# A change to a kernel

A Trainium2 kernel in raw Bass. Each change is traced through the code before it is run; then its result is given, and at the end why.

## The inputs

From the reference program:

~~~python
D_MODEL = 1024
BATCH = 1
SEQ = 512
DEPTH = 1
CHUNK = 64
Q_BLOCK = 128
EPS = 1e-6
H_A = 4
DH_A = 64
W_A = H_A * 2 * DH_A
H_B = 8
DH_B = 64
W_B = H_B * DH_B
H_I = 4
D_I = 64
TOPK_MAX = 256
N_MEM = 256
H_X = 4
DH_X = D_MODEL // H_X
N_GROUPS = 4
EXP_PER_GROUP = 8
N_EXPERTS = N_GROUPS * EXP_PER_GROUP
TOP_K_INNER = 2
D_EXPERT = 512
MOE_BLOCK = 256
IN_WIDTHS = (H_A * 2 * DH_A, H_A * 2 * DH_A, H_A * 2 * DH_A, H_B * DH_B, DH_B, DH_B, H_I * D_I, D_I, H_I)
D_IN = sum(IN_WIDTHS)
IN_SPLITS = tuple(sum(IN_WIDTHS[:i + 1]) for i in range(len(IN_WIDTHS) - 1))
kernel_name = "hybrid_diff_dsa_hiermoe_block"
_drawn_inputs = setup_inputs
def setup_inputs(seed: int = 0) -> dict:
    key = jax.random.key(seed)
    ks = jax.random.split(key, 32)
    def nrm(k, shape, scale):
        return jax.random.normal(k, shape, jnp.float32) * scale
    def gain(k, shape):
        return 1.0 + 0.02 * jax.random.normal(k, shape, jnp.float32)
    L, D = DEPTH, D_MODEL
    return {
        "x": nrm(ks[0], (BATCH, SEQ, D), 1.0),
        "mem": nrm(ks[1], (BATCH, N_MEM, D), 1.0),
        "mix_norm": gain(ks[2], (L, D)),
        "w_in": nrm(ks[3], (L, D, D_IN), D ** -0.5),
        "lam_q1": nrm(ks[4], (L, DH_A), 0.1),
        "lam_k1": nrm(ks[5], (L, DH_A), 0.1),
        "lam_q2": nrm(ks[6], (L, DH_A), 0.1),
        "lam_k2": nrm(ks[7], (L, DH_A), 0.1),
        "diff_subln": gain(ks[8], (L, 2 * DH_A)),
        "w_branch_a": nrm(ks[9], (L, W_A, D), W_A ** -0.5),
        "w_branch_b": nrm(ks[10], (L, W_B, D), W_B ** -0.5),
        "w_gate": nrm(ks[11], (L, D, 2 * D), D ** -0.5),
        "b_gate": nrm(ks[12], (L, 2 * D), 0.02),
        "w_out": nrm(ks[13], (L, D, D), D ** -0.5),
        "cross_norm": gain(ks[14], (L, D)),
        "mem_norm": gain(ks[15], (L, D)),
        "w_cq": nrm(ks[16], (L, D, D), D ** -0.5),
        "w_ckv": nrm(ks[17], (L, D, 2 * D), D ** -0.5),
        "w_co": nrm(ks[18], (L, D, D), D ** -0.5),
        "ffn_norm": gain(ks[19], (L, D)),
        "w_group": nrm(ks[20], (L, D, N_GROUPS), D ** -0.5),
        "b_group": nrm(ks[21], (L, N_GROUPS), 0.01),
        "w_router": nrm(ks[22], (L, D, N_EXPERTS), D ** -0.5),
        "b_router": nrm(ks[23], (L, N_EXPERTS), 0.01),
        "w1": nrm(ks[24], (L, N_EXPERTS, D, D_EXPERT), D ** -0.5),
        "w3": nrm(ks[25], (L, N_EXPERTS, D, D_EXPERT), D ** -0.5),
        "w2": nrm(ks[26], (L, N_EXPERTS, D_EXPERT, D), D_EXPERT ** -0.5),
        "final_norm": gain(ks[27], (D,)),
    }
def setup_inputs(seed=0):
    import zlib
    import numpy as np
    out = dict(_drawn_inputs(seed))
    spreads = {}
    factors = {'lam_q2': 2.759,
     'b_gate': 4.429,
     'cross_norm': 6.169,
     'mem_norm': 8.0,
     'b_group': 56.736,
     'b_router': 33.808,
     'final_norm': 9.706,
     'ffn_norm': 8.0}
    for name, (base, spread) in spreads.items():
        noise = np.random.default_rng([zlib.crc32(name.encode()), seed]).standard_normal(out[name].shape)
        drawn = base * np.exp(spread * noise) if base else spread * noise
        out[name] = __import__('jax').numpy.asarray(drawn.astype(out[name].dtype))
    for name, factor in factors.items():
        out[name] = (out[name] * factor).astype(out[name].dtype)
    return out
~~~

## The kernel

This version passes the check below. Parts that the changes do not touch are left out, as marked.

~~~python
# ... lines 1 to 3 stand in the diff
EPS = 1e-6
D = 1024
SEQ = 512
P = 128
KT = D // P
TT = SEQ // P
CHUNK = 64
H_A, DH_A = 4, 64
H_B, DH_B = 8, 64
H_I, D_I = 4, 64
K_SEL = min(256, SEQ // 4)
N_MEM = 256
# ... lines 16 to 19 left out
NE = NG * EPG
DE = 512
BLK = 64
TOPK = 2
# ... lines 24 to 26 left out
NOQ = NQ - NE // 2
# ... lines 28 to 35 left out
def build(nc, x, mem, mix_norm, w_in, lam_q1, lam_k1, lam_q2, lam_k2, diff_subln, w_branch_a, w_branch_b,
# ... lines 37 to 45 left out
    def at(name, shape, dtype, start, offset=0):
        return nc.alloc_sbuf_tensor_at(name, shape, dtype, offset=start + offset)
    KB = 1024
    R_RAW = region(48 * KB)
    R_W = region(32 * KB)
    R_A = region(32 * KB)
    R_B = region(32 * KB)
    R_C = region(41 * KB)
    R_H = region(16 * KB)
    R_S = region(8 * KB - 1200)
    WORK1, DIST, ZERO = R_S, R_S + KB, R_S + 3 * KB
    small_at = [4 * KB]
    WCH = 2048
# ... lines 59 to 62 left out
    E_SLOTS = [R_A, R_RAW + 32 * KB, R_B, R_RAW, R_RAW + 16 * KB, R_W + 16 * KB * CO_PART, R_W + 16 * KB * (1 - CO_PART), R_B + 16 * KB, R_A + 16 * KB]
    NS = len(E_SLOTS)
    eraw = [at(f"eraw{s}", [P, 2 * WCH], f32, a) for s, a in enumerate(E_SLOTS)]
# ... lines 66 to 71 left out
    xf = at("xf", [P, TT, D], f32, R_A, 16 * KB)
# ... lines 73 to 100 left out
    gain_o = at("gain_o", [P, D], f32, R_C, 4 * KB)
    RT = 1988
    rt = at("rt", [P, RT], f32, R_C, 8 * KB)
    NW = 64
# ... lines 105 to 115 left out
    XT = [at(f"XT{b}", [P, KT, P], f32, R_C, (24, 8)[b] * KB) for b in (0, 1)]
    sg = at("sg", [P, DE], f32, R_C, 20 * KB)
    Hs = at("Hs", [P, DE], f32, R_C, 22 * KB)
    HT = at("HT", [P, 4, P], f32, R_C, 28 * KB)
    gg = at("gg", [P, DE], f32, R_C, 30 * KB)
# ... lines 121 to 127 stand in the diff
    gg_o = at("gg_o", [P, 4, BLK], f32, R_C, 21 * KB)
    XTo = at("XTo", [P, KT, BLK], f32, R_C, 24 * KB)
# ... lines 130 to 143 left out
    one_lane = at("one_lane", [P, TOPK * TT, P], bf16, R_C, 34 * KB)
    one_pair = at("one_pair", [P, TOPK * TT, NE // 2], f32, R_C, 36 * KB)
    by_p = at("by_p", [P, TOPK * TT, NE // 2], bf16, R_C, 36 * KB + 512)
    by_tile = at("by_tile", [P, TOPK * TT, NE // 2], bf16, R_C, 36 * KB + 768)
    by_gate = [at(f"by_gate{i}", [P, TOPK * TT, NE // 2], bf16, R_C, 37 * KB + 256 * i) for i in range(3)]
# ... lines 149 to 158 left out
    def small(name, shape, dtype=f32):
# ... lines 160 to 164 left out
        assert small_at[0] <= 8 * KB - 1200, small_at
        return t
# ... lines 167 to 172 stand in the diff
    ones_f = at("ones_f", [P, P], f32, ZERO)
    neglam = small("neglam", [P, 4])
    ss = small("ss", [P, 16])
    rs = small("rs", [P, 16])
    nw = small("nw", [P, 16])
    vv = small("vv", [P, 16])
    sqr = small("sqr", [P, 16])
# ... lines 180 to 183 left out
    g12 = small("g12", [P, TOPK, TT])
    slot_f = small("slot_f", [P, TOPK * TT])
    twice = small("twice", [P, TOPK * TT])
    x_at = small("x_at", [P, NE // 2], i32)
    lane_col = small("lane_col", [P, 1])
    pair_slots = small("pair_slots", [P, NE // 2])
    pair_gates = small("pair_gates", [P, NE // 2])
    gate_part = [small(f"gate_part{i}", [P, TOPK * TT], bf16) for i in range(3)]
    gate_rest = small("gate_rest", [P, TOPK * TT])
    lane = small("lane", [P, P])
# ... lines 194 to 226 left out
    xrows = nc.dram_tensor("xrows", (SEQ, D), f32).ap()
    ps = [nc.alloc_psum_tensor(f"ps{b}", [P, 512], f32) for b in range(8)]
# ... lines 229 to 241 left out
        for half in (0, 1):
# ... lines 243 to 269 left out
    for n, (_, parts) in enumerate(chunks):
# ... lines 271 to 273 left out
        ncol, parts = chunks[n]
# ... lines 275 to 277 left out
    UNITS = A_UNITS + B_UNITS
# ... lines 279 to 394 left out
    use, fills = {}, [0]
    def fill(*key):
        use[key] = (fills[0] % 8, fills[0] // 8)
# ... lines 398 to 402 left out
        elif s in use:
            continue
        elif kind in ("cols", "xT", "mT", "cT", "fm", "vbwi", "vbwiT", "index", "yT", "rank", "x_at", "av"):
# ... lines 406 to 411 left out
        elif s in (("part", 0), ("part", TT - 1)):
# ... lines 413 to 422 left out
        elif kind in ("merge_a", "merge_b"):
            fill("merge", *s[1:], "ab".index(kind[-1]))
        elif kind in ("cscore", "ctr", "cav"):
            for m in (0, 1):
                fill(*s, m)
    bank_uses = [max([n + 1 for b, n in use.values() if b == bank] or [0]) for bank in range(8)]
    sem = nc.alloc_semaphore
# ... lines 430 to 436 stand in the diff
    const_done, keys_copied = sem("const_done"), sem("keys_copied")
    lam_sum, lam_exp = sem("lam_sum"), sem("lam_exp")
    router_scaled, h2_rooted = sem("router_scaled"), sem("h2_rooted")
    n_sum, n_mean, n_root, n_out = (sem(n) for n in ("norm_sum", "norm_mean", "norm_root", "norm_out"))
# ... lines 441 to 450 left out
    blk_loaded, xt_done, xt_kept, e_wused = sem("blk_loaded"), sem("xt_done"), sem("xt_kept"), sem("e_wused")
    sg_done, gg_done, h_done, turned, ht_kept = sem("sg_done"), sem("gg_done"), sem("h_done"), sem("turned"), sem("ht_kept")
    y_half, yh_kept, yl_kept, s_done = sem("y_half"), sem("yh_kept"), sem("yl_kept"), sem("s_done")
    comb_made, comb_added = sem("comb_made"), sem("comb_added")
    over_loaded, over_pe, over_act, over_dve = (sem(f"over_{n}") for n in ("loaded", "pe", "act", "dve"))
    xf_pooled = sem('xf_pooled')
    xf_stored, x_tab, x_found = sem("xf_stored"), sem("x_tab"), sem("x_found")
    diag_made, rows_made, gate_tab, gates_found = sem("diag_made"), sem("rows_made"), sem("gate_tab"), sem("gates_found")
    rows_spread = sem("rows_spread")
    cleared = sem("cleared")
    over_seen, over_clear, over_tab, over_chain = sem("over_seen"), sem("over_clear"), sem("over_tab"), sem("over_chain")
# ... lines 462 to 468 stand in the diff
    for name, tiles in (("x", TT), ("ya", 1), ("mem", MT), ("h1", TT), ("h2", TT), ("out", TT)):
        NORM_NO[name] = roots[0] + 1
        roots[0] += {"x": TT // 2, "h2": TT, "out": TT // 2}.get(name, 1)
        NORMS[name] = tiles
        OUT_UPTO[name] = sum(NORMS.values())
        SUM_UPTO[name] = sum(n for a, n in NORMS.items() if a != "ya")
# ... lines 475 to 480 left out
    halves = [s[1] for s in steps if s[0] == "tm" and s[3] == 0]
# ... lines 482 to 490 left out
        elif n in CH_BR:
# ... lines 492 to 497 left out
    NPAIR = NE // 2
    SEQ_W = []
    for p in range(NPAIR + 1):
        for q, c in ((p, 0), (p, 1), (p - 1, 4), (p - 1, 5), (p, 2), (p, 3)):
            if 0 <= q < NPAIR:
                SEQ_W += [(2 * q, c), (2 * q + 1, c)]
# ... lines 504 to 534 stand in the diff
    def comb_bank(p, j):
# ... lines 536 to 543 stand in the diff
    w2v_last = w2[0].rearrange("e (k p) n -> e p k n", p=P)
    def expert_src(e, c, n):
        v = (w1v, w3v, w2v)[c // 2]
        if c >= 4 and isinstance(e, int) and e // 2 == NPAIR - 1:
            v = w2v_last
        rows = 4 if c < 4 else 2
        k = slice(rows * (c % 2), rows * (c % 2 + n))
        if isinstance(e, int):
            return v[e, :, k]
        return v[bass.ds(e, 1), :, k].rearrange("e p k n -> (e p) k n")
    def row_tile(kk):
# ... lines 555 to 560 stand in the diff
    with block:
        @block.sync
        def _(sp):
            sp.dma_start(crows[0:8, :], mix_norm[0].rearrange("(k p) -> k p", p=P)).then_inc(in_loaded, 16)
# ... lines 565 to 571 left out
            def load_chunk(n):
                if n >= RING:
                    sp.wait_ge(w_lo, n - RING + 1)
                ncol, parts = chunks[n]
# ... lines 576 to 588 stand in the diff
                    sp.wait_ge(bank_full[b], n + 1)
                    sp.dma_start(gain_x[:, :], ffn_norm[0].rearrange("(p k) -> p k", k=KT)).then_inc(gain_loaded, 16)
                    sp.dma_start(gain_o[:, :], final_norm.partition_broadcast(P)).then_inc(gain_loaded, 16)
                    sp.dma_start(wr[:, :, 0:NG], w_group[0].rearrange("(k p) n -> p k n", p=P)).then_inc(gain_loaded, 16)
# ... lines 593 to 607 left out
            for n, places in ((3, (0, 1)), (4, (2,))):
                sp.wait_ge(w_lo, [c for c in range(NCH) if c % RING in places][-1] + 1)
                load_place(n)
            sp.wait_ge(*used_when(CH_CO[1]))
# ... lines 612 to 626 stand in the diff
                with sp.Fori(NE, n_over + NE) as i:
                    e = sp.value_load(over_i[0:1, bass.ds(i - (NE - 1), 1)], min_val=0, max_val=NE - 1)
                    sp.wait_ge(e_wused, len(SEQ_W))
# ... lines 630 to 636 stand in the diff
        @block.gpsimd
        def _(pool):
            links = [0]
            def link(ins):
                links[0] += 1
                ins.then_inc(pool_chain, 1)
                pool.wait_ge(pool_chain, links[0])
# ... lines 644 to 663 left out
            pool.wait_ge(bank_full[b], n + 1)
            link(pool.memset(wr[:, :, NG + NE:], 0.0))
            link(pool.memset(ones[:, :], 2.0))
            link(pool.affine_select(out=tri[:, :], in_=ones[:, :], compare_op=ALU.is_gt, fill=0.0,
# ... lines 668 to 686 stand in the diff
            take_pair(1)
            for p in range(2, NPAIR):
# ... lines 689 to 692 left out
            with pool.If(n_over > 0):
                with pool.Fori(NE, n_over + NE) as i:
                    pool.wait_ge(over_found, i - (NE - 1))
                    pool.sem_inc(over_seen, 1)
                    pool.memset(blk[0:BLK, :], 0.0).then_inc(over_clear, 1)
                    pool.wait_ge(over_clear, i - (NE - 1))
                    pool.sem_inc(over_seen, 1)
# ... lines 700 to 708 stand in the diff
                b, n = use[key]
                act.wait_ge(bank_full[b], n + 1)
# ... lines 711 to 716 left out
            def root(name, c, step=0):
                act.wait_ge(n_mean, NORM_NO[name] + step)
                act.activation(sqr[:, c], vv[:, c], ACT.Sqrt).then_inc(n_root, 1)
            def norm(name):
                src = {"x": xrow, "mem": mrow}.get(name, h)
# ... lines 722 to 742 left out
            for s in steps:
# ... lines 744 to 755 left out
                elif kind == "co":
                    t = s[1]
                    if t == 0:
                        act.activation(sqr[:, 15:16], ident[:, 0:1], ACT.Sqrt)
                        act.wait_ge(const_done, 2)
                        act.activation(odd_b[:, :, :], odd_e[:, :].unsqueeze(1).to_broadcast([P, TT, NE]), ACT.Copy,
                                       scale=0.5 / P).then_inc(odd_spread, 1)
# ... lines 763 to 769 left out
                elif s == ("partout", 0):
                    c = slice(0, P * (TT - 1))
                    act.activation(log_part[:, c], tile_of(*s)[:, c], ACT.Copy).then_inc(freed(*s), 1)
                elif kind == "hx":
# ... lines 774 to 780 stand in the diff
                    act.wait_ge(n_sum, SUM_UPTO["h1"] - TT + t)
                    for n in CH_WO:
                        copied("tm", n, t)
                    act.activation(junk_raw[:, :], h[:, t, :], ACT.Square, accum_out=ss[:, t:t + 1]).then_inc(n_sum, 1)
# ... lines 785 to 940 left out
            def rows_kept(p):
                if p == 0:
                    act.wait_ge(x_halves, 1)
                else:
                    act.wait_ge(xt_done, p + 1)
                if p >= 2:
                    act.wait_ge(e_wused, both_used(p - 2, 3))
# ... lines 948 to 956 stand in the diff
                    act.wait_ge(e_wused, both_used(p - 1, 5))
                act.activation(HT[:, :, :], ps[3][:, :].rearrange("p (f n) -> p f n", n=P), ACT.Copy).then_inc(ht_kept, 1)
# ... lines 959 to 965 left out
            def output(p):
                if p:
                    act.wait_ge(comb_made, NC * p)
                for n in (0, 1):
                    if n == 0:
                        act.wait_ge(y_half, p + 1)
                    else:
# ... lines 973 to 978 stand in the diff
                act.wait_ge(e_wused, both_used(p, 1))
# ... lines 980 to 982 left out
                if p:
# ... lines 984 to 994 stand in the diff
            output(NPAIR - 1)
# ... lines 996 to 1012 left out
            act.activation(sqr[:, 15:16], ident[:, 0:1], ACT.Sqrt)
            for t in range(TT):
# ... lines 1015 to 1024 stand in the diff
            def link(ins):
                links[0] += 1
                ins.then_inc(dve_chain, 1)
                dve.wait_ge(dve_chain, links[0])
# ... lines 1029 to 1037 left out
            def inverse_root(name, n, c, step=0):
                v, r, w = vv[:, c], rs[:, c], nw[:, c]
                if name != "x" and step == 0:
                    dve.wait_ge(n_out, OUT_UPTO[name] - NORMS[name])
                dve.tensor_scalar(v, ss[:, c], 1.0 / n, EPS, ALU.mult, ALU.add).then_inc(n_mean, 1)
                dve.wait_ge(n_root, NORM_NO[name] + step)
                link(dve.reciprocal(r, sqr[:, c]))
                link(dve.tensor_tensor(w, r, r, ALU.mult))
                link(dve.tensor_tensor(w, w, v, ALU.mult))
                link(dve.tensor_scalar(w, w, -0.5, 1.5, ALU.mult, ALU.add))
                link(dve.tensor_tensor(r, r, w, ALU.mult))
# ... lines 1049 to 1273 left out
                p = tile_of("logits", half)
# ... lines 1275 to 1305 left out
            def pair_hots(one_pair, values):
                for v, col in values:
                    if col is None:
                        ins = dve.tensor_scalar(v[:, :, :], one_pair[:, :, :], p_col[:, 0:1], None, ALU.mult)
                    else:
                        ins = dve.tensor_tensor(v[:, :, :], one_pair[:, :, :],
                                                col[:, :].unsqueeze(2).to_broadcast(one_pair.shape), ALU.mult)
                return ins
# ... lines 1314 to 1322 left out
                                   tile_of("rank")[:, 0:TT * NE].unsqueeze(1).to_broadcast(by_choice), ALU.mult))
            link(dve.tensor_reduce(twice[:, :], rank_of[:, :, :], AX.X, ALU.add))
            for k in range(TOPK):
                wide = [P, TT, P]
                c = slice(TT * k, TT * (k + 1))
                dve.tensor_tensor(one_lane[:, c, :], lane2[:, :].unsqueeze(1).to_broadcast(wide),
                                  twice[:, c].unsqueeze(2).to_broadcast(wide), ALU.is_equal).then_inc(x_tab, 1)
            dve.wait_ge(route_exp, 2)
            link(dve.tensor_reduce(r_gsum, r_gexp, AX.X, ALU.add))
            link(dve.scalar_tensor_tensor(r_gsum, r_e2, 1.0, r_gsum, ALU.add, ALU.mult))
# ... lines 1333 to 1338 stand in the diff
                              ALU.subtract).then_inc(freed("rank"), 1)
            copied("rank")
            counts = r_rank[:, TT, :]
            wide = [P, SEQ // BLK - 1, NE]
# ... lines 1343 to 1348 left out
            rank = r_rank[:, 0:TT, :]
# ... lines 1350 to 1353 left out
            oh_k = r_oh2.rearrange("p (k t) e -> p k (t e)", k=TOPK)
            link(dve.scalar_tensor_tensor(oh_k, oh_k, 0.5,
# ... lines 1356 to 1364 stand in the diff
                                       r_iota[:, 0:MAX_OVER].unsqueeze(2).to_broadcast(wide), ALU.is_le))
                link(dve.tensor_reduce(r_list[:, 1:], r_cmp, AX.X, ALU.add))
# ... lines 1367 to 1379 stand in the diff
                    dve.wait_ge(e_wused, both_used(p - 2, 3))
# ... lines 1381 to 1386 stand in the diff
                dve.scalar_tensor_tensor(S[:, :], slot_row[:, 1, :], slots, S[:, :].bitcast(f32),
                                         ALU.is_equal, ALU.add).then_inc(s_done, 1)
# ... lines 1389 to 1402 left out
            def body(p):
# ... lines 1404 to 1409 left out
                if p:
                    add_half(p - 1, 0)
                    if p + 1 < NPAIR:
                        add_half(p - 1, 1)
# ... lines 1414 to 1419 stand in the diff
                                             ALU.mult, ALU.mult).then_inc(h_done, 1)
                else:
                    for half, bank in enumerate(U_BANK):
# ... lines 1423 to 1427 left out
                        dve.scalar_tensor_tensor(Hs[:, c], gg[:, c], pair_gates[:, p:p + 1], ps[bank][:, 0:DE // 2],
                                                 ALU.mult, ALU.mult).then_inc(h_done, 1)
                if p == NPAIR - 1:
                    add_half(p - 1, 1)
                owned(p)
# ... lines 1433 to 1442 stand in the diff
            rest(NPAIR - 1)
            with dve.If(n_over > 0):
# ... lines 1445 to 1452 left out
                wide = [P, TOPK * TT, NOQ]
# ... lines 1454 to 1464 left out
                with dve.Fori(NE, n_over + NE) as i:
# ... lines 1466 to 1485 left out
                    for (t, n), bank in zip(LAST_COMB, LAST_BANK):
                        v = h[:, t, 512 * n:512 * n + 512]
# ... lines 1488 to 1503 stand in the diff
                b, n = use[key]
                if n:
# ... lines 1506 to 1519 left out
            def pair_table(o, one_lane, lanes, values):
                for j in range(TOPK * TT):
                    for v in values:
# ... lines 1523 to 1529 stand in the diff
            for s in steps:
                kind = s[0]
# ... lines 1532 to 1801 left out
                elif kind == "x_at":
                    o = opened(*s)
                    pe.wait_ge(pairs_known, 2)
                    for j in range(TOPK * TT):
                        pe.wait_ge(x_tab, 1 + j // TT)
                        for v in (by_p, by_tile):
# ... lines 1808 to 1848 stand in the diff
                            elif kk == KT - 1 and m:
                                ins.then_inc(u_half, 1)
            def turn_last(half):
                p = NPAIR - 1
                pe.wait_ge(h_done, p + half + 1)
                for ff in (2 * half, 2 * half + 1):
                    ins = pe.transpose(ps[U_BANK[half]][:, P * (ff % 2):P * (ff % 2) + P], Hs[:, hidden_tile(ff, p)], ident[:, :])
                ins.then_inc(turned, 1)
            def turn_hidden(p):
                pe.wait_ge(h_done, p + 1)
                if 0 < p < NPAIR - 1:
                    pe.wait_ge(comb_added, NC * p)
                for ff in range(4):
# ... lines 1862 to 1879 stand in the diff
                        if (n, f) == (1, 1):
                            ins.then_inc(e_wused, 1)
# ... lines 1882 to 1886 left out
            def combine_half(p, half):
                pe.wait_ge(s_done, 2 * p + 2)
                pe.wait_ge(yl_kept, 2 * p + 2)
                for j in range(NC // 2 * half, NC // 2 * (half + 1)):
                    if half and comb_bank(p, j) == COMB_BANK[j]:
                        pe.wait_ge(comb_added, NC * p + j - NC // 2 + 1)
# ... lines 1893 to 1899 stand in the diff
                    up(p, 0, (2, 3))
                    up(p, 1)
# ... lines 1902 to 1929 stand in the diff
                    pe.wait_ge(gg_done, p + 1)
                    combine_half(p - 1, 1)
# ... lines 1932 to 1944 stand in the diff
            n_over = pe.value_load(over_i[0:1, 0:1], min_val=0, max_val=MAX_OVER)
            down(NPAIR - 1, 4)
# ... lines 1947 to 2010 left out
~~~

## The check

Each version is built for the chip and then run in the instruction-level simulator with its race detector on. The run must end, and the outputs must be finite and agree with the reference within bounds. A version can fail by a data race, a semaphore race, a deadlock, NaN or inf, wrong values, a read of memory that it has not written, or a refusal by the build. The simulator fills memory that was never written with NaN and refuses most reads of bytes that still belong to an earlier tile.

## Change 1, to the kernel above

~~~diff
--- before.py
+++ after.py
@@ -1,3 +1,4 @@
+import collections
 import math
 import concourse.bass as bass
 from concourse import mybir
@@ -121,7 +122,8 @@
     Yh = at("Yh", [P, D], f32r, R_C)
     Yl = at("Yl", [P, D], f32r, R_C, 32 * KB)
     S = at("S", [P, SEQ], f32r, R_C, 39 * KB)
-    diag = at("diag", [P, TOPK * TT, P], f32, R_C)
+    diag = [at(f"diag{k}", [P, TT, P], f32, R_C, (38, 22)[k] * KB) for k in range(TOPK)]
+    spare = [at(f"spare{k}", [P, 512], f32, R_C, (28, 32, 0, 2)[k] * KB) for k in range(4)]
     slot_row = at("slot_row", [P, TOPK, SEQ], f32, R_C, 12 * KB)
     junk_t = at("junk_t", [P, D], f32, R_C, 8 * KB)
     sg_o = at("sg_o", [P, 4, BLK], f32, R_C, 20 * KB)
@@ -167,6 +169,7 @@
     work = [None, at("work1", [P, 256], f32, WORK1), at("work2", [P, 384], f32, R_RAW, 44 * KB),
             at("work3", [P, 512], f32, R_RAW, 46 * KB)]
     dist = at("dist", [P, SEQ], f32, DIST)
+    mark = at("mark", [P, 1], f32, WORK1)
     ident = small("ident", [P, P])
     cols = small("cols", [P, 49])
     wi = small("wi", [P, TT, H_I])
@@ -430,7 +433,8 @@
     bank_full = [sem(f"bank_full{b}") for b in range(8)]
     bank_free = [sem(f"bank_free{b}") for b in range(8)]
     raw_loaded = [sem(f"raw_loaded{s}") for s in range(RING)]
-    e_loaded = [sem(f"e_loaded{s}") for s in range(NS)]
+    e_loaded = [[sem(f"e_loaded{s}_{half}") for half in (0, 1)] for s in range(NS)]
+    spare_loaded, rows_used, gather_begun = sem("spare_loaded"), sem("rows_used"), sem("gather_begun")
     w_hi, w_lo, half_used = sem("w_hi"), sem("w_lo"), sem("half_used")
     in_loaded, mem_loaded, h_loaded, gain_loaded = (sem(n) for n in ("in_loaded", "mem_loaded", "h_loaded", "gain_loaded"))
     x_loaded = [sem(f"x_loaded{t}") for t in range(TT)]
@@ -462,7 +466,7 @@
     over_found, over_x, over_link = sem("over_found"), sem("over_x"), sem("over_link")
     over_read = sem("over_read")
     odd_spread, pairs_known, x_halves, x_firsts = (sem(n) for n in ("odd_spread", "pairs_known", "x_halves", "x_firsts"))
-    u_half, out_by_root, out_rooted, out_done = (sem(n) for n in ("u_half", "out_by_root", "out_rooted", "out_done"))
+    u_half, gain_halved, out_done = (sem(n) for n in ("u_half", "gain_halved", "out_done"))
     out_scaled = [sem(f"out_scaled{t}") for t in range(TT)]
     NORMS, SUM_UPTO, OUT_UPTO, NORM_NO = {}, {}, {}, {}
     roots = [0]
@@ -504,31 +508,22 @@
     W_AT = {ec: n for n, ec in enumerate(SEQ_W)}
     def both_used(p, c):
         return W_AT[2 * p + 1, c] + 1
-    HALVED = [(0, 0), (0, 1), (0, 2), (1, 0), (1, 1)] + [(p, m) for p in (NPAIR - 2, NPAIR - 1) for m in range(3)]
-    LOADS, PLACE, LAST_OF = [], {}, {}
-    took = [0]
-    def take_place(parts):
-        slot = took[0] % NS
-        took[0] += 1
-        for e, c, n, start in parts:
-            free_at = max([LAST_OF.get((slot, start + WCH * i), 0) for i in range(n)])
-            LOADS.append((slot, start, e, c, n, free_at))
-        upto = 16 * sum(load[0] == slot for load in LOADS)
-        for e, c, n, start in parts:
-            for i in range(n):
-                PLACE[e, c + i] = slot, start + WCH * i, upto
-        last = max(W_AT[e, c + n - 1] for e, c, n, _ in parts)
-        for i in (0, 1):
-            LAST_OF[slot, WCH * i] = last + 1
-    for e, c in SEQ_W:
-        if e % 2 or c % 2:
+    SPARE_AT = 8
+    FIRST = [n for n in range(2 * NS + 1) if n != SPARE_AT]
+    def place_of(n):
+        at_ = n - (n > SPARE_AT)
+        return at_ // 2 % NS, at_ % 2
+    def free_at(n):
+        before = n - 2 * NS
+        return before if before <= SPARE_AT else before + 1
+    REFILLED = [2 * NS + 1, 2 * NS + 2]
+    PIECES = {n: [slice(0, 2), slice(2, 4)] for n in REFILLED}
+    PLACE, dmas = {}, collections.Counter()
+    for n, ec in enumerate(SEQ_W):
+        if n == SPARE_AT:
             continue
-        if (e // 2, c // 2) in HALVED:
-            for half in (0, 1):
-                take_place([(e, c + half, 1, 0), (e + 1, c + half, 1, WCH)])
-        else:
-            for m in (0, 1):
-                take_place([(e + m, c, 2, 0)])
+        dmas[place_of(n)] += len(PIECES.get(n, (None,)))
+        PLACE[ec] = *place_of(n), 16 * dmas[place_of(n)]
     COMB = [(t, n) for t in range(TT) for n in (0, 1)]
     NC = len(COMB)
     COMB_BANK = [(6, 3, 4, 5)[i % 4] for i in range(NC)]
@@ -536,8 +531,9 @@
         return (6, 3, 7, 1)[j % 4] if p == NPAIR - 2 and j >= NC // 2 else COMB_BANK[j]
     LAST_COMB = [(0, 0), (1, 0), (0, 1), (1, 1), (2, 0), (2, 1), (3, 0), (3, 1)]
     U_BANK = [2, 0]
-    OUT_ACT = 1
     LAST_BANK = [6, 3, 1, 2, 0, 7, 4, 5]
+    IDLE_BANK = [b for b in range(8) if b not in [use[k][0] for k in (("logits", 0), ("logits", 1), ("rank",), ("x_at",))]][0]
+    GATE_BANK = 4 if IDLE_BANK != 4 else 5
     w1v = w1[0].rearrange("e (p k) n -> e p k n", k=8)
     w3v = w3[0].rearrange("e (p k) n -> e p k n", k=8)
     w2v = w2[0].rearrange("e (p k) n -> e p k n", k=4)
@@ -555,6 +551,11 @@
         return slice(kk, D, 8)
     def hidden_tile(ff, p=0):
         return slice(P * ff, P * ff + P) if p == NPAIR - 1 else slice(ff, DE, 4)
+    def unit_rows(e, c, k):
+        if W_AT[e, c] == SPARE_AT:
+            return spare[k][:, :]
+        slot, half, _ = PLACE[e, c]
+        return eraw[slot][:, WCH * half + 512 * k:WCH * half + 512 * k + 512]
     def place_view(slot, start, c, n):
         return eraw[slot][:, start:start + WCH * n].rearrange("p (k n) -> p k n", n=512 if c < 4 else D)
     block = nc.Block()
@@ -576,13 +577,17 @@
                 dst = raw[n % RING][:, 0:chunk_cols(n)].rearrange("p (k n) -> p k n", n=ncol)
                 for src, k0, k1, c0, nc_ in parts:
                     sp.dma_start(dst[:, k0:k1, c0:c0 + nc_], src).then_inc(raw_loaded[n % RING], 16)
-            def load_expert(n):
-                slot, start, e, c, halves, _ = LOADS[n]
-                sp.dma_start(place_view(slot, start, c, halves), expert_src(e, c, halves)).then_inc(e_loaded[slot], 16)
+            def load_unit(n, rows=None):
+                e, c = SEQ_W[n]
+                slot, half = place_of(n)
+                dst, src = place_view(slot, WCH * half, c, 1), expert_src(e, c, 1)
+                if rows is not None:
+                    dst, src = dst[:, rows], src[:, rows]
+                sp.dma_start(dst, src).then_inc(e_loaded[slot][half], 16)
             def load_place(slot):
-                for n in range(2 * slot, 2 * slot + 2):
-                    assert LOADS[n][0] == slot
-                    load_expert(n)
+                for n in FIRST[2 * slot:2 * slot + 2]:
+                    assert place_of(n)[0] == slot
+                    load_unit(n)
             for s in steps:
                 if s == ("norm", "h2"):
                     b, n = use[LAST_CAV]
@@ -612,15 +617,27 @@
             load_place(5)
             b, n = use["tm", CH_CO[1], TT - 1]
             sp.wait_ge(bank_full[b], n + 1)
-            for n in range(6, NS - 1):
-                load_place(n)
-            sp.wait_ge(xf_stored, 8 * TT)
-            sp.wait_ge(xf_pooled, 8 * TT)
-            sp.wait_ge(blk_loaded, 16)
+            load_place(6)
+            sp.wait_ge(n_out, OUT_UPTO["h1"] + TT)
+            load_place(7)
+            b, n = use["logits", 1]
+            sp.wait_ge(bank_full[b], n + 1)
+            e, c = SEQ_W[SPARE_AT]
+            for k in range(4):
+                sp.dma_start(spare[k][:, :], expert_src(e, c, 1)[:, k]).then_inc(spare_loaded, 16)
+            sp.wait_ge(xf_stored, 16 * (TT - 1))
+            sp.wait_ge(xf_pooled, 16)
+            sp.wait_ge(gather_begun, 1)
             load_place(NS - 1)
-            for n in range(2 * NS, len(LOADS)):
-                sp.wait_ge(e_wused, LOADS[n][-1])
-                load_expert(n)
+            sp.wait_ge(rows_used, 2)
+            for n in REFILLED:
+                load_unit(n, PIECES[n][0])
+            for n in REFILLED:
+                sp.wait_ge(e_wused, free_at(n))
+                load_unit(n, PIECES[n][1])
+            for n in range(REFILLED[-1] + 1, len(SEQ_W)):
+                sp.wait_ge(e_wused, free_at(n))
+                load_unit(n)
             sp.wait_ge(slots_done, 1)
             n_over = sp.value_load(over_i[0:1, 0:1], min_val=0, max_val=MAX_OVER)
             with sp.If(n_over > 0):
@@ -630,7 +647,7 @@
                     sp.wait_ge(over_pe, i * 5 - (NE * 5 - 1))
                     for c in range(6):
                         sp.dma_start(place_view(c // 2, WCH * (c % 2), c, 1), expert_src(e, c, 1)).then_inc(over_loaded, 16)
-            for t in (0, 2, 1, 3):
+            for t in range(TT):
                 sp.wait_ge(out_scaled[t], 1)
                 sp.dma_start(out[0, P * t:P * t + P, :], h[:, t, :]).then_inc(out_done, 16)
             sp.wait_ge(out_done, 16 * TT)
@@ -668,19 +685,20 @@
                                     base=0, pattern=[[1, P]], channel_multiplier=-1))
             pool.iota(rt[:, 64:64 + NE], pattern=[[1, NE]], base=0, channel_multiplier=0,
                       allow_small_or_imprecise_dtypes=True).then_inc(const_done, 1)
-            for t in range(1, TT, 2):
-                pool.wait_ge(n_out, OUT_UPTO["h1"] + t + 1)
-                pool.dma_start(xrows[P * t:P * t + P, :], xf[:, t, :]).then_inc(xf_pooled, 16)
+            pool.wait_ge(n_out, OUT_UPTO["h1"] + 2)
+            pool.dma_start(xrows[P:2 * P, :], xf[:, 1, :]).then_inc(xf_pooled, 16)
             def take_pair(p):
                 pool.memset(blk[:, :], 0.0).then_inc(cleared, 1)
                 pool.wait_ge(cleared, p + 1)
                 if p == 0:
-                    pool.wait_ge(xf_stored, 8 * TT)
-                    pool.wait_ge(xf_pooled, 8 * TT)
+                    pool.wait_ge(xf_stored, 16 * (TT - 1))
+                    pool.wait_ge(xf_pooled, 16)
                     pool.wait_ge(x_found, 1)
                 pool.indirect_dma_start(out=blk[:, :], out_offset=None, in_=xrows,
                                         in_offset=bass.IndirectOffsetOnAxis(ap=x_at[:, p:p + 1], axis=0),
                                         bounds_check=SEQ - 1, oob_is_err=False).then_inc(blk_loaded, 16)
+                if p == 0:
+                    pool.memset(mark[:, :], 0.0).then_inc(gather_begun, 1)
             pool.wait_ge(onehots, 1)
             take_pair(0)
             pool.wait_ge(xt_done, 1)
@@ -700,9 +718,6 @@
                     pool.indirect_dma_start(out=blk[0:BLK, :], out_offset=None, in_=xrows,
                                             in_offset=bass.IndirectOffsetOnAxis(ap=cur_i[:, 0:1], axis=0),
                                             bounds_check=SEQ - 1, oob_is_err=False).then_inc(over_x, 16)
-            pool.wait_ge(out_rooted, 2)
-            pool.wait_ge(out_by_root, 1)
-            pool.tensor_tensor(h[:, OUT_ACT, :], h[:, OUT_ACT, :], gain_o[:, :], ALU.mult).then_inc(out_scaled[OUT_ACT], 1)
         @block.scalar
         def _(act):
             def tile_of(*key):
@@ -774,7 +789,7 @@
                     t = s[1]
                     act.wait_ge(h2_rooted, t + 1)
                     act.activation(xf[:, t, :], h[:, t, :], ACT.Copy, scale=rs[:, t:t + 1]).then_inc(n_out, 1)
-                    if t % 2 == 0:
+                    if t != 1:
                         store_row(t)
                 elif kind == "h1sum":
                     t = s[1]
@@ -948,9 +963,10 @@
                 act.wait_ge(gain_loaded, 16 * 6)
                 for k in range(4):
                     ins = act.activation(XT[p % 2][:, k, :], ps[0][:, P * k:P * k + P], ACT.Copy, scale=gain_x[:, k:k + 1])
-                    if p == 0 and k < 3:
+                    if p == 0:
                         ins.then_inc(x_firsts, 1)
-                ins.then_inc(xt_kept, 1)
+                if p:
+                    ins.then_inc(xt_kept, 1)
             def hidden(p):
                 act.wait_ge(turned, p + 1)
                 if p:
@@ -973,6 +989,7 @@
                         act.wait_ge(e_wused, both_used(p, 5))
                     act.activation(Yh[:, 512 * n:512 * n + 512], ps[4 + n][:, :], ACT.Copy).then_inc(yh_kept, 1)
             rows_kept(0)
+            act.activation(gain_o[:, :], gain_o[:, :], ACT.Copy, scale=-0.5).then_inc(gain_halved, 1)
             for p in range(NPAIR):
                 if p:
                     hidden(p - 1)
@@ -984,11 +1001,12 @@
                     output(p - 1)
                 if p == 0:
                     act.wait_ge(slots_done, 1)
+                if p + 1 < NPAIR:
+                    rows_kept(p + 1)
+                if p == 0:
                     for k, bank in enumerate((3, 6)):
                         act.wait_ge(rows_made, k + 1)
                         act.activation(slot_row[:, k, :], ps[bank][:, :], ACT.Copy).then_inc(rows_spread, 1)
-                if p + 1 < NPAIR:
-                    rows_kept(p + 1)
             n_over = act.value_load(over_i[0:1, 0:1], min_val=0, max_val=MAX_OVER)
             last_hidden(0)
             last_hidden(1)
@@ -1015,10 +1033,8 @@
                 act.wait_ge(comb_added, NC * (NPAIR - 1) + LAST_COMB.index((t, 1)) + 1)
                 act.wait_ge(n_sum, SUM_UPTO["h2"] + t)
                 act.activation(junk_t[:, :], h[:, t, :], ACT.Square, accum_out=ss[:, t:t + 1]).then_inc(n_sum, 1)
-                if t % 2 == 1:
-                    root("out", slice(t - 1, t + 1), t // 2)
-            act.wait_ge(out_rooted, 1)
-            act.activation(h[:, OUT_ACT, :], h[:, OUT_ACT, :], ACT.Copy, scale=rs[:, OUT_ACT:OUT_ACT + 1]).then_inc(out_by_root, 1)
+                if t >= 2:
+                    root("out", slice(2 * t - 4, 2 * t - 2), t - 2)
         @block.vector
         def _(dve):
             links = [0]
@@ -1333,6 +1349,13 @@
             link(dve.reciprocal(g12[:, 0, :], r_gsum))
             link(dve.tensor_tensor(g12[:, 1, :], g12[:, 0, :], r_e2, ALU.mult))
             dve.tensor_scalar(x_at[:, :], tile_of("x_at")[:, 0:NE // 2], float(NONE_AT), None, ALU.add).then_inc(x_found, 1)
+            gate_of = g12[:, :, :].rearrange("p k t -> p (k t)")
+            link(dve.tensor_copy(gate_part[0][:, :], gate_of))
+            link(dve.tensor_tensor(gate_rest[:, :], gate_of, gate_part[0][:, :], ALU.subtract))
+            link(dve.tensor_copy(gate_part[1][:, :], gate_rest[:, :]))
+            link(dve.tensor_tensor(gate_rest[:, :], gate_rest[:, :], gate_part[1][:, :], ALU.subtract))
+            link(dve.tensor_copy(gate_part[2][:, :], gate_rest[:, :]))
+            pair_hots(one_pair, list(zip(by_gate, gate_part))).then_inc(gate_tab, 1)
             p = tile_of("rank")[:, 0:(TT + 1) * NE].rearrange("p (t e) -> p t e", e=NE)
             dve.tensor_copy(r_rank[:, TT, :], p[:, TT, :])
             dve.tensor_tensor(r_rank[:, 0:TT, :], p[:, 0:TT, :], odd_e[:, :].unsqueeze(1).to_broadcast([P, TT, NE]),
@@ -1356,9 +1379,10 @@
                                           r_tmp.rearrange("p t e -> p (t e)").unsqueeze(1).to_broadcast([P, TOPK, TT * NE]),
                                           ALU.mult, ALU.mult))
             link(dve.tensor_reduce(slot_f[:, :], r_oh2, AX.X, ALU.add))
-            wide = [P, TOPK * TT, P]
-            dve.tensor_tensor(diag[:, :, :], ident[:, :].unsqueeze(1).to_broadcast(wide),
-                              slot_f[:, :].unsqueeze(2).to_broadcast(wide), ALU.mult).then_inc(diag_made, 1)
+            wide = [P, TT, P]
+            for k in range(TOPK):
+                dve.tensor_tensor(diag[k][:, :, :], ident[:, :].unsqueeze(1).to_broadcast(wide),
+                                  slot_f[:, TT * k:TT * (k + 1)].unsqueeze(2).to_broadcast(wide), ALU.mult).then_inc(diag_made, 1)
             def rest_of_tables():
                 wide = [P, MAX_OVER, NE]
                 link(dve.tensor_tensor(r_cmp, r_end.unsqueeze(1).to_broadcast(wide),
@@ -1367,13 +1391,6 @@
                 link(dve.tensor_scalar(r_list[:, 1:], r_list[:, 1:], float(NE - 1), None, ALU.min))
                 link(dve.tensor_copy(r_list[:, 0:1], r_end[:, NE - 1:NE]))
                 dve.tensor_copy(over_i[:, :], r_list).then_inc(slots_done, 1)
-                gate_of = g12[:, :, :].rearrange("p k t -> p (k t)")
-                link(dve.tensor_copy(gate_part[0][:, :], gate_of))
-                link(dve.tensor_tensor(gate_rest[:, :], gate_of, gate_part[0][:, :], ALU.subtract))
-                link(dve.tensor_copy(gate_part[1][:, :], gate_rest[:, :]))
-                link(dve.tensor_tensor(gate_rest[:, :], gate_rest[:, :], gate_part[1][:, :], ALU.subtract))
-                link(dve.tensor_copy(gate_part[2][:, :], gate_rest[:, :]))
-                pair_hots(one_pair, list(zip(by_gate, gate_part))).then_inc(gate_tab, 1)
             def rows_kept(p):
                 dve.wait_ge(xt_done, p + 1)
                 if p >= 2:
@@ -1381,6 +1398,8 @@
                 dve.tensor_tensor(XT[p % 2][:, 4:8, :], ps[7][:, :].rearrange("p (k n) -> p k n", n=P),
                                   gain_x[:, 4:8].unsqueeze(2).to_broadcast([P, 4, P]), ALU.mult).then_inc(xt_kept, 1)
             def owned(p):
+                if p == 0:
+                    dve.wait_ge(rows_spread, TOPK)
                 slots = pair_slots[:, p:p + 1]
                 dve.tensor_scalar(S[:, :], slot_row[:, 0, :], slots, None, ALU.is_equal).then_inc(s_done, 1)
                 dve.wait_ge(s_done, 2 * p + 1)
@@ -1414,6 +1433,8 @@
                 dve.wait_ge(gg_done, p + 1)
                 if p:
                     dve.wait_ge(turned, p)
+                else:
+                    dve.wait_ge(rows_made, TOPK)
                 if p < NPAIR - 1:
                     dve.wait_ge(e_wused, both_used(p, 3))
                     dve.scalar_tensor_tensor(Hs[:, :], gg[:, :], pair_gates[:, p:p + 1], ps[2][:, :],
@@ -1433,10 +1454,9 @@
             rows_kept(0)
             rest_of_tables()
             dve.wait_ge(gates_found, 1)
-            dve.tensor_copy(pair_gates[:, :], ps[4][:, 0:NE // 2])
-            link(dve.tensor_copy(lane_col[:, :], ps[4][:, NE // 2:NE // 2 + 1]))
+            dve.tensor_copy(pair_gates[:, :], ps[GATE_BANK][:, 0:NE // 2])
+            link(dve.tensor_copy(lane_col[:, :], ps[GATE_BANK][:, NE // 2:NE // 2 + 1]))
             link(dve.tensor_scalar(pair_slots[:, :], pairs[:, 0:NE // 2], lane_col[:, 0:1], None, ALU.add))
-            dve.wait_ge(rows_spread, TOPK)
             for p in range(NPAIR):
                 body(p)
             n_over = dve.value_load(over_i[0:1, 0:1], min_val=0, max_val=MAX_OVER)
@@ -1488,16 +1508,34 @@
                         ins = dve.tensor_tensor(v, ps[bank][:, :], v, ALU.add)
                     ins.then_inc(over_dve, 1)
                     dve.wait_ge(over_dve, i * 4 - (NE * 4 - 4))
+            def mean(step):
+                c = slice(2 * step, 2 * step + 2)
+                dve.wait_ge(n_sum, SUM_UPTO["h2"] + 2 * step + 2)
+                dve.tensor_scalar(vv[:, c], ss[:, c], 1.0 / D, EPS, ALU.mult, ALU.add).then_inc(n_mean, 1)
+            def minus_two_roots(step):
+                c = slice(2 * step, 2 * step + 2)
+                r, w = rs[:, c], nw[:, c]
+                dve.wait_ge(n_mean, NORM_NO["out"] + step)
+                dve.wait_ge(n_root, NORM_NO["out"] + step)
+                link(dve.reciprocal(r, sqr[:, c]))
+                link(dve.tensor_tensor(w, r, r, ALU.mult))
+                link(dve.tensor_tensor(w, w, vv[:, c], ALU.mult))
+                link(dve.scalar_tensor_tensor(r, w, -3.0, r, ALU.add, ALU.mult))
+            def scaled(t):
+                dve.scalar_tensor_tensor(h[:, t, :], h[:, t, :], rs[:, t:t + 1], gain_o[:, :],
+                                         ALU.mult, ALU.mult).then_inc(out_scaled[t], 1)
             for j in range(NC):
                 add_one(NC * (NPAIR - 1) + j, *LAST_COMB[j], LAST_BANK[j])
-            for step in (0, 1):
-                dve.wait_ge(n_sum, SUM_UPTO["h2"] + 2 * step + 2)
-                inverse_root("out", D, slice(2 * step, 2 * step + 2), step)
-                dve.sem_inc(out_rooted, 1)
-                for t in (2 * step, 2 * step + 1):
-                    if t != OUT_ACT:
-                        dve.scalar_tensor_tensor(h[:, t, :], h[:, t, :], rs[:, t:t + 1], gain_o[:, :],
-                                                 ALU.mult, ALU.mult).then_inc(out_scaled[t], 1)
+                if j == NC - 2:
+                    mean(0)
+            dve.wait_ge(gain_halved, 1)
+            minus_two_roots(0)
+            scaled(0)
+            mean(1)
+            scaled(1)
+            minus_two_roots(1)
+            scaled(2)
+            scaled(3)
         @block.tensor
         def _(pe):
             def opened(*key):
@@ -1523,7 +1561,6 @@
                         ins = pe.matmul(o, one_lane[:, j, lanes], v[:, j, :], start=(j == 0 and v is values[0]),
                                         stop=(j == TOPK * TT - 1 and v is values[-1]))
                 return ins
-            IDLE_BANK = [b for b in range(8) if b not in [use[k][0] for k in (("logits", 0), ("logits", 1), ("rank",), ("x_at",))]][0]
             def stay_awake(n):
                 for _ in range(n):
                     pe.matmul(ps[IDLE_BANK][:, 0:256], ident[:, :], gain_o[:, 0:256], start=True, stop=True)
@@ -1808,41 +1845,46 @@
                             ins = pe.matmul(o[:, 0:NE // 2], one_lane[:, j, :], v[:, j, :], start=(j == 0 and v is by_p),
                                             stop=(j == TOPK * TT - 1 and v is by_tile))
                     ins.then_inc(full(*s), 1)
-                    stay_awake(9)
+                    stay_awake(3)
             def transpose_rows(p):
                 pe.wait_ge(blk_loaded, 16 * (p + 1))
                 if p:
-                    pe.wait_ge(xt_kept, 2 * p)
+                    pe.wait_ge(xt_kept, 2 * p - 1)
                 for k in range(KT):
                     ins = pe.transpose(ps[7 * (k // 4)][:, P * (k % 4):P * (k % 4) + P], blk[:, row_tile(k)], ident[:, :])
                     if p == 0 and k == KT // 2 - 1:
                         ins.then_inc(x_halves, 1)
                 ins.then_inc(xt_done, 1)
+            def loaded(p, c):
+                for e in (2 * p, 2 * p + 1):
+                    if W_AT[e, c] == SPARE_AT:
+                        pe.wait_ge(spare_loaded, 64)
+                    else:
+                        slot, half, upto = PLACE[e, c]
+                        pe.wait_ge(e_loaded[slot][half], upto)
             def up(p, c, ks=range(4)):
-                at_ = [PLACE[2 * p + m, c] for m in (0, 1)]
-                for slot, _, upto in at_:
-                    pe.wait_ge(e_loaded[slot], upto)
+                loaded(p, c)
                 for k in ks:
                     kk = 4 * (c % 2) + k
-                    for m, (slot, first, _) in enumerate(at_):
+                    for m in (0, 1):
                         rows = slice(BLK * m, BLK * m + BLK)
-                        ins = pe.matmul(ps[1 + c // 2][rows, :], XT[p % 2][:, kk, rows], eraw[slot][:, first + 512 * k:first + 512 * k + 512],
+                        ins = pe.matmul(ps[1 + c // 2][rows, :], XT[p % 2][:, kk, rows], unit_rows(2 * p + m, c, k),
                                         start=(kk == 0), stop=(kk == KT - 1))
                         if k == 3:
                             ins.then_inc(e_wused, 1)
+                        elif (p, c, k) == (0, 0, 1):
+                            ins.then_inc(rows_used, 1)
             def last_up(c):
                 p = NPAIR - 1
-                at_ = [PLACE[2 * p + m, c] for m in (0, 1)]
-                for slot, _, upto in at_:
-                    pe.wait_ge(e_loaded[slot], upto)
+                loaded(p, c)
                 for half in (0, 1):
                     h0 = DE // 2 * half
                     for k in range(4):
                         kk = 4 * (c % 2) + k
-                        for m, (slot, first, _) in enumerate(at_):
+                        for m in (0, 1):
                             rows = slice(BLK * m, BLK * m + BLK)
                             ins = pe.matmul(ps[U_BANK[half]][rows, 0:DE // 2], XT[p % 2][:, kk, rows],
-                                            eraw[slot][:, first + 512 * k + h0:first + 512 * k + h0 + DE // 2],
+                                            unit_rows(2 * p + m, c, k)[:, h0:h0 + DE // 2],
                                             start=(kk == 0), stop=(kk == KT - 1))
                             if k == 3 and half:
                                 ins.then_inc(e_wused, 1)
@@ -1862,18 +1904,15 @@
                     ins = pe.transpose(ps[3][:, P * ff:P * ff + P], Hs[:, hidden_tile(ff)], ident[:, :])
                 ins.then_inc(turned, 1)
             def down(p, c):
-                at_ = [PLACE[2 * p + m, c] for m in (0, 1)]
-                for slot, _, upto in at_:
-                    pe.wait_ge(e_loaded[slot], upto)
+                loaded(p, c)
                 pe.wait_ge(ht_kept, p + 2 if (p, c) == (NPAIR - 1, 5) else p + 1)
                 if c == 4 and p:
                     pe.wait_ge(comb_added, NC * p if p < NPAIR - 1 else NC * p - NC // 2)
                 for n, f in [(0, 0), (1, 0), (0, 1), (1, 1)] if c == 4 else [(0, 0), (0, 1), (1, 0), (1, 1)]:
                     ff = 2 * (c - 4) + f
-                    for m, (slot, first, _) in enumerate(at_):
+                    for m in (0, 1):
                         rows = slice(BLK * m, BLK * m + BLK)
-                        ins = pe.matmul(ps[4 + n][rows, :], HT[:, ff, rows],
-                                        eraw[slot][:, first + D * f + 512 * n:first + D * f + 512 * n + 512],
+                        ins = pe.matmul(ps[4 + n][rows, :], HT[:, ff, rows], unit_rows(2 * p + m, c, 2 * f + n),
                                         start=(ff == 0), stop=(ff == 3))
                         if (n, ff, m) == (0, 3, 1):
                             ins.then_inc(y_half, 1)
@@ -1893,7 +1932,7 @@
                     combine(*COMB[j], comb_bank(p, j))
             def body(p):
                 if p:
-                    pe.wait_ge(xt_kept, 2 * p + 2)
+                    pe.wait_ge(xt_kept, 2 * p + 1)
                     pe.wait_ge(gg_done, p)
                     up(p, 0, (0, 1))
                     turn_hidden(p - 1)
@@ -1902,28 +1941,25 @@
                     down(p - 1, 4)
                     down(p - 1, 5)
                 else:
-                    for k in range(3):
+                    for k in range(4):
                         pe.wait_ge(x_firsts, k + 1)
                         up(p, 0, (k,))
-                    pe.wait_ge(xt_kept, 2)
-                    up(p, 0, (3,))
-                    up(p, 1)
-                    pe.wait_ge(gate_tab, 1)
-                    pair_table(ps[4][:, 0:NE // 2], one_lane, slice(0, P), by_gate)
-                    pe.matmul(ps[4][:, NE // 2:NE // 2 + 1], lane[:, :], ident[:, 0:1], start=True, stop=True).then_inc(gates_found, 1)
-                    pe.wait_ge(diag_made, 1)
+                    pe.wait_ge(xt_kept, 1)
+                    for c in (1, 2, 3):
+                        up(p, c)
+                    transpose_rows(p + 1)
                     for k, bank in enumerate((3, 6)):
-                        pe.matmul(ps[bank][:, :], ones_f[:, :], diag[:, TT * k:TT * (k + 1), :], start=True, stop=True).then_inc(rows_made, 1)
+                        pe.wait_ge(diag_made, k + 1)
+                        pe.matmul(ps[bank][:, :], ones_f[:, :], diag[k][:, :, :], start=True, stop=True).then_inc(rows_made, 1)
+                    return
                 if p + 1 < NPAIR:
                     transpose_rows(p + 1)
-                if p:
-                    pe.wait_ge(h_done, p)
+                pe.wait_ge(h_done, p)
                 if p < NPAIR - 1:
                     up(p, 2)
                 else:
                     last_up(2)
-                if p:
-                    combine_half(p - 1, 0)
+                combine_half(p - 1, 0)
                 if p == NPAIR - 1:
                     last_up(3)
                     turn_last(0)
@@ -1932,13 +1968,17 @@
                     turn_last(1)
                     return
                 up(p, 3, (0, 1))
-                if p:
-                    combine_half(p - 1, 1)
+                combine_half(p - 1, 1)
                 up(p, 3, (2, 3))
             for b in range(8):
                 if bank_uses[b] and b != use["x_at",][0]:
                     pe.wait_ge(bank_free[b], bank_uses[b])
             pe.wait_ge(x_found, 1)
+            pe.wait_ge(gate_tab, 1)
+            o = ps[GATE_BANK]
+            pair_table(o[:, 0:NE // 2], one_lane, slice(0, P), by_gate)
+            pe.matmul(o[:, NE // 2:NE // 2 + 1], lane[:, :], ident[:, 0:1], start=True, stop=True).then_inc(gates_found, 1)
+            stay_awake(2)
             transpose_rows(0)
             for p in range(NPAIR):
                 body(p)
~~~

### Trace

1. The diff in order, no judgement.
- `diag` becomes two 2 KiB tiles at R_C 38 and 22 KiB. `spare[0..3]` are added at 28, 32, 0 and 2 KiB, and `mark` at WORK1.
- `e_loaded` is split per half. `spare_loaded`, `rows_used`, `gather_begun` and `gain_halved` are new.
- Expert placement becomes one unit per half slot, with unit 8 in `spare` and units 19 and 20 loaded in two pieces.
- `IDLE_BANK` moves up, and `GATE_BANK` (4 or 5) is new.
- SP gets new loads and waits. Pool stores only row tile 1, and the last multiply leaves Pool.
- Act stores tiles 0, 2, 3, signals `x_firsts` four times, skips `xt_kept` at p 0, halves `gain_o`, and copies `slot_row` after `rows_kept(1)`.
- DVE builds the gate tables earlier, and `rows_spread` moves into `owned(0)`. `rows_made` is waited for before Hs, and the tail is rewritten.
- PE builds the gate table before `transpose_rows(0)`. The diag matmuls (banks 3 and 6) follow all of pair 0's ups and `transpose_rows(1)`.

2. Do placements and thresholds agree? SEQ_W begins with (0,0),(1,0),(0,1),(1,1),(0,2),(1,2),(0,3),(1,3) as 0..7. Then (2,0) is 8 and is the spare unit, (3,0) is 9, (3,3) is 19 and (4,0) is 20.
- `place_of(19)` has at_ 18, which is slot 0 half 0, formerly unit 0; `free_at(19)` is 1.
- Unit 20 takes half 1 after unit 1; `free_at` is 2.
- Unit 26 has at_ 25 and replaces unit 7; `free_at` 8 is right. Unit 27 has at_ 26 and replaces unit 9; before = 9, so 10 is right.

Piece 0 is rows 0 and 1, issued after `rows_used` 2, which both m matmuls at k 1 raise. Matmuls complete in program order, so k 0 and 1 are read by then. The threshold for unit 19 is 16*(1+2) = 48, the full total. These counts agree.

3. Can the spare tiles be overwritten early? spare0 is HT's 28..30 KiB, spare1 lies in Yl's 32..36, and spare2 and spare3 are Yh's 0..4. `up(1, 0, (0, 1))` reads spare0 and spare1 before `turn_hidden(0)`. Act's `hidden(0)` waits for `turned` 1, after those reads. spare2 and spare3 are read by `up(1,0,(2,3))`, before `down(0,4)`; `output(0)` waits for `y_half`, which comes later. The four DMAs reach 64, the value waited for. Who used these bytes earlier is on lines left out. Nothing printed conflicts.

4. XT bookkeeping. `xt_kept` now gets DVE(0), Act(1), DVE(1), so 3 means pair 1 is whole. `pe.wait_ge(xt_kept, 2 * p + 1)` at p=1 is 3, and `transpose_rows(2)` also waits for 3. `transpose_rows(1)` waits for 1, and Act's reads of bank 0 are covered by the `x_firsts` waits 1..4 in PE body 0. XT[1] covers 8..12 KiB, inside `rt` (8 KiB + 7952 bytes); Act waits for `slots_done` before `rows_kept(1)`, which follows the last read of `r_list`. No overlap in time is left there.

5. Gate table. DVE makes `by_gate` before PE's `pe.wait_ge(gate_tab, 1)`, and nothing in that stretch needs a later PE result. PE has waited for every bank except x_at's, and `x_found` covers that one. DVE reads GATE_BANK before body(0), and `down(0,4)` comes after `h_done` 1. `stay_awake(2)` reads `gain_o`; Act halves it after `rows_kept(0)`, which waits for `x_halves`, raised by a later PE instruction. Closed.

6. Output tail. Newton gives r(1.5 - 0.5w); the new line gives r(w - 3), which is -2 times that, and the gain carries -0.5. `mean(0)` follows add index 6. Act's squares of tiles 0 and 1 need adds 2 and 3, and `root` step 0 at t=2 waits for `mean(0)`. Step 1 at t=3 needs `mean(1)`, which needs four sums; tile 3 needs add 7, done before. No cycle. `scaled(1)` reads `rs` after a `link`.

7. The moved `rows_spread` wait. It stood before `for p in range(NPAIR): body(p)` on DVE, so every `h_done` implied that Act had copied banks 3 and 6 into `slot_row`. What did it protect?
- S (39..41 KiB) over diag[0] (38..40): `owned(0)` now waits for it. Held.
- Hs over diag[1] (both 22..24): `dve.wait_ge(rows_made, TOPK)` comes before Hs. Held, since rows_made 2 follows both matmul reads.
- Bank 6: `combine_half(0, ...)` waits for `s_done` 2, which follows `owned(0)` and so `rows_spread`. Held.
- Bank 3: the next PE writer is `turn_hidden(0)`, with `pe.transpose(ps[3][:, ...])`. This needs a trace.

8. Bank 3 at p=0 and 1. PE ends body 0 with the matmuls into ps[3] (rows_made 1) and ps[6] (rows_made 2), then returns. Act runs `rows_kept(1)` (xt_kept raised), waits for rows_made 1, and reads ps[3] into slot_row[0]. It raises rows_spread to 1 only when done.
DVE body(0) waits for `gg_done` 1, `rows_made` 2 and `e_wused` 8, writes Hs and raises `h_done` to 1. Only afterwards does `owned(0)` wait for rows_spread 2.
PE body(1) waits for xt_kept 3, gg_done 1, the loads of (2,0) and (3,0), then in `turn_hidden(0)` for h_done 1. The comb_added wait is skipped since `0 < p` is false. It then writes ps[3].

9. Does any of those waits imply Act's read is complete? xt_kept 3 holds Act's increment from `rows_kept(1)`, issued before the copy. gg_done 1 precedes DVE's Hs write and so cannot follow rows_spread. rows_made comes from PE itself and e_wused from PE matmuls. spare_loaded and the first e_loaded come from SP, whose waits here name no later Act work. Act's next signal to PE through bank 3 is `ht_kept`, in `hidden(0)`, after `turned`, so later than the write. PE's `up(1,0,(0,1))` only spends time.
Act's copy and PE's transposes on bank 3 are therefore unordered. If the copy were late, slot_row[0] would hold hidden values. The Trainium skill's PSUM page says two engines on one bank and quadrant at once raise a collision and asks for a semaphore guard by bank.

10. Remaining place: `gather_begun` comes from a memset behind the gather, and slot 8 (xf) is loaded after xf_stored 48 and xf_pooled 16. xrows, not xf, feeds the gather, so this holds.

11. Weighing. Counts, placement and the tail arithmetic hold on the printed lines. The one missing order is Act's read of ps[3] against `turn_hidden(0)`, opened by moving the `rows_spread` wait behind `h_done`. Timing may usually keep them apart, but no semaphore does, so a race report is expected first.

Verdict before the run: it fails with a data race (chance of passing: 24 in 100).

### Result

The version failed with a data race.

~~~text
PsumBankConflict: PSUM bank conflict (core 0): PE WRITE(ps3) and the earlier Activation READ(ps3) both use PSUM bank 3, partitions 0-31, and nothing orders them: the earlier instruction is Activation instruction #448 and engine PE is only synchronized with Activation instructions through #447.
Prior Instruction I-1924 : ACT Activation wait:S[rows_made]>=1 out=[dt.float32@slot_row_129_set:[[1024, 128], [1, 512]]] in=[dt.float32@ps3_set:[[512, 128], [1, 512]], 0, 1, 0] func=ActivationFunctionType.Copy  update:S[rows_spread]++1
Current Instruction I-7812 :  PE Matmult wait:S[h_done]>=1 out=[dt.float32@ps3_set:[[512, 128], [1, 128]]] in=[dt.float32@ident_182_set:[[128, 128], [1, 128]], dt.float32@Hs_117_set:[[512, 128], [4, 128]]] start_tensor_calc=True stop_tensor_calc=True is_transpose=True tile_size=(128, 128) tile_position=(0, 0) 
~~~

## Trying a fix

Step 9 found this fault. Activation instruction #448 (I-1924) is the `slot_row[:, 0, :]` copy from `ps3`, and I-7812 is a transpose in `turn_hidden(0)`. Its `h_done` wait reaches only #447. PE needs the copy's own increment, `rows_spread` 1, which leaves DVE's moved wait in place.

~~~diff
--- before.py
+++ after.py
@@ -1898,4 +1898,6 @@
                 ins.then_inc(turned, 1)
             def turn_hidden(p):
+                if p == 0:
+                    pe.wait_ge(rows_spread, 1)
                 pe.wait_ge(h_done, p + 1)
                 if 0 < p < NPAIR - 1:
~~~

The first increment of `rows_spread` comes on completion of the bank 3 copy, so the transposes follow that read. The copy needs only PE work of body 0 and `slots_done`, so no cycle appears. The second increment follows the first on Act, so the count of 1 is safe. Bank 6 stays behind `s_done`. The remaining risk is a hidden second fault, such as an earlier user of the `spare`, `diag` or `mark` bytes on left-out lines. Chance of passing: 83 in 100.

The patched version passed the check.

The patched version passed: the wait cures the fault, with no run on a chip. The try's "Its `h_done` wait reaches only #447" is not what the message says: #447 is as far as all of PE's waits together reach. On the printed lines the last activation before the copy is the end of `rows_kept(1)`, and PE reaches it through `xt_kept` 3. The forecast's "needs only PE work of body 0 and `slots_done`" is too narrow: `rows_kept(1)` also waits for `gain_loaded`, already met in `rows_kept(0)`, and part of Act's loop is left out. No second fault showed among the spare bytes.

## Why change 1 failed

The deciding rule, from the message and the Trainium skill's PSUM page, is that accesses by two engines to one bank and quadrant need ordering. Before the change, DVE's `dve.wait_ge(rows_spread, TOPK)` ahead of the pair loop made `h_done` 1 imply both copies. On a chip an overlap raises PSUM_COLLISION and wrong reads, and a late copy would read transposed Hs; whether timing lets that happen is not run.

The trace in hindsight. The verdict was right. Steps 7 to 9 decided it: the moved `rows_spread` wait, the single `h_done` wait, and `xt_kept` 3, whose last Act increment comes before the copy. Recounted: units 19 and 20 in slot 0, `free_at` 1, 2, 8 and 10, 48 for unit 19, `xt_kept` 3, -2 times the root: all hold. Step 9's reason about `gg_done` 1 is loose: preceding the Hs write does not by itself show that it cannot follow the copy, since the line that raises it is left out. The message settles it, because PE had waited for `gg_done` 1 and was still not synchronized with the copy. Step 3 left the earlier owners of the spare bytes, and step 5 part of the waiting, to lines left out; the patched version, with only the bank 3 wait added, clears the check there. Step 7's finding that bank 6 is held also stands, since that version adds nothing for it.

To carry over. When a wait is moved later on one engine, list every signal which that engine raises between the old place and the new one, and every other engine that relied on the wait through such a signal. Then check what the awaited instruction reads or writes, PSUM banks included, against the next conflicting access on those engines; in PSUM any access by another engine to the same bank and quadrant conflicts.
